# A change to a kernel

A Trainium2 kernel in raw Bass. Each change is traced through the code before it is run; then its result is given, and at the end why.

## The inputs

From the reference program:

~~~python
D_MODEL = 1024
BATCH = 1
SEQ = 256
DEPTH = 1
D_MIX = D_MODEL
MLA_HEADS = 8
MLA_NOPE = 64
MLA_ROPE = 32
MLA_V = 64
MLA_Q_RANK = 384
MLA_KV_RANK = 256
ROPE_BASE = 10000.0
MOBA_HEADS = 8
MOBA_HEAD_DIM = 64
MOBA_BLOCK = 256
MOBA_TOPK = 3
Q_BLOCK = 128
D_FF = 2816
FFN_RES = 0.5
EPS = 1e-6
NEG_INF = -1e30
IN_SPLITS = (MLA_Q_RANK, MLA_KV_RANK, MLA_ROPE,
             MOBA_HEADS * MOBA_HEAD_DIM, MOBA_HEADS * MOBA_HEAD_DIM, MOBA_HEADS * MOBA_HEAD_DIM)
D_IN = sum(IN_SPLITS)
D_CAT = MLA_HEADS * MLA_V + MOBA_HEADS * MOBA_HEAD_DIM
DEPTH_2 = 2
CHUNK = 64
N_MIXERS = 4
NORM_EPS = 1e-6
PLE_DIM = 256
SSD_D_INNER = 2 * D_MODEL
SSD_HEAD_DIM = 64
SSD_HEADS = SSD_D_INNER // SSD_HEAD_DIM
SSD_GROUPS = 4
SSD_HEADS_PER_GROUP = SSD_HEADS // SSD_GROUPS
SSD_STATE = 128
SSD_CONV = 4
SSD_CONV_DIM = SSD_D_INNER + 2 * SSD_GROUPS * SSD_STATE
SSD_IN_DIM = SSD_D_INNER + SSD_CONV_DIM + SSD_HEADS
RET_HEADS = 4
RET_QK_DIM = D_MODEL // RET_HEADS
DIFF_HEADS = 8
def setup_inputs(seed=0):
    out = dict(first_inputs(seed))
    for name, value in second_inputs(seed + 1).items():
        if name != "x":
            out[name + "_2"] = value
    return out
def setup_inputs(seed=0):
    import zlib
    import numpy as np
    out = dict(_drawn_inputs(seed))
    spreads = {}
    factors = {'ffn1_norm': 4.05,
     'mix_norm': 4.4,
     'mla_q_norm': 8.0,
     'mla_kv_norm': 8.0,
     'ffn2_norm': 5.013,
     'ffn_norm_2': 5.385,
     'ple_norm_2': 5.606,
     'ret_norm_2': 3.23}
    for name, (base, spread) in spreads.items():
        noise = np.random.default_rng([zlib.crc32(name.encode()), seed]).standard_normal(out[name].shape)
        drawn = base * np.exp(spread * noise) if base else spread * noise
        out[name] = __import__('jax').numpy.asarray(drawn.astype(out[name].dtype))
    for name, factor in factors.items():
        out[name] = (out[name] * factor).astype(out[name].dtype)
    return out
~~~

## The kernel

This version passes the check below. Parts that the changes do not touch are left out, as marked.

~~~python
from contextlib import ExitStack
import numpy as np
import concourse.bass as bass
from concourse import mybir
ALU = mybir.AluOpType
ACT = mybir.ActivationFunctionType
AX_X = mybir.AxisListType.X
F32 = mybir.dt.float32
F32R = mybir.dt.float32r
I32 = mybir.dt.int32
U32 = mybir.dt.uint32
P = 128
S = 256
NT = S // P
D = 1024
KD = D // P
# ... lines 17 to 19 left out
BANK = 512
# ... lines 21 to 24 left out
HIGHS = 3
AHEAD = 2
Q_RANK, KV_RANK, ROPE, HALF = 384, 256, 32, 16
NOPE, VD, HD, HEADS = 64, 64, 64, 8
# ... lines 29 to 31 left out
SOFT_RING = 3
TRI = 3 * P
DI = 2048
SSD_HEADS, SSD_GROUPS, SSD_P = 32, 4, 64
HEADS_OF_GROUP = SSD_HEADS // SSD_GROUPS
SSD_RING = 4
TURN_BANKS = ((0, 1, 6, 7, 2, 3, 4, 5), (0, 1, 4, 5, 6, 7, 2, 3))
CONV_DIM = DI + 2 * SSD_GROUPS * P
# ... lines 40 to 45 stand in the diff
ROWS = NT * PEER_HEADS
# ... lines 47 to 49 left out
C_ID, C_TRI, C_STRI = 0, 128, 256
# ... lines 51 to 59 left out
V_QN, V_KVN, V_DTB, V_ALOG, V_SKIP, V_END = 0, 384, 640, 672, 704, 736
# ... lines 61 to 66 stand in the diff
U_SSD = 1 + CONV_PAIRS + 8 + 8
U_PEER = 1 + 8
U_PLE = 4 + 1
# ... lines 70 to 73 left out
A_SSD = A_FFN2 + U_FFN
A_PEER0 = A_SSD + U_SSD
A_PLE0 = A_PEER0 + U_PEER
A_RET = A_PLE0 + U_PLE
A_PEER1 = A_RET + U_RET
A_PLE1 = A_PEER1 + U_PEER
# ... lines 80 to 110 left out
def build(nc, x, pos_row, pos_col, consts_d, ret_consts_d, vecs_d, gains_d, gain_cols_d, wide_d, units_d, conv_d, pt_d, uv0, uv1, out):
    with ExitStack() as ctx:
        def sb(name, shape, dt=F32):
            return ctx.enter_context(nc.sbuf_tensor(name, shape, dt))
        def sem(name):
            return ctx.enter_context(nc.semaphore(name))
# ... lines 117 to 120 left out
        bank = [ctx.enter_context(nc.psum_tensor(f"bank{i}", [P, BANK], F32)) for i in range(8)]
        h = sb("h", [P, NT, D])
        xn = sb("xn", [P, NT, D])
        xT = (sb("xT_hi", [P, KD, S], F32R),
              sb("xT_lo", [P, KD, S], F32R))
# ... lines 126 to 128 left out
        gain_col = sb("gain_col", [P, len(T_OF), KD])
# ... lines 130 to 132 left out
        vecs = sb("vecs", [P, V_END])
# ... lines 134 to 143 left out
        ident = consts[:, C_ID:C_ID + P]
# ... lines 145 to 153 left out
        def region(offsets, name, *dims, place=arena):
            size = int(np.prod(dims))
            at = offsets[0]
            offsets[0] += size
            assert offsets[0] <= ARENA, (name, offsets[0])
            flat = place[:, at:at + size]
            if len(dims) == 1:
                return flat
            letters = "abcd"[:len(dims)]
            return flat.rearrange(f"p ({' '.join(letters)}) -> p {' '.join(letters)}",
                                  **{k: v for k, v in zip(letters[1:], dims[1:])})
        def parts(offsets, name, *dims):
            return [region(offsets, f"{name}_{part}", *dims, place=arena_rounded) for part in ("hi", "lo")]
        at = [0]
# ... lines 168 to 190 left out
        at = [at_k]
# ... lines 192 to 195 left out
        at = [at_soft]
# ... lines 197 to 209 left out
        at = [0]
# ... lines 211 to 219 left out
        cb = region(at, "cb", SSD_GROUPS, TRI)
        cumT = parts(at, "cumT", TRI)
        one_hot = region(at, "one_hot", P, place=arena_rounded)
        later = region(at, "later", P, place=arena_rounded)
# ... lines 224 to 229 stand in the diff
        at = [0]
# ... lines 231 to 233 left out
        rgate = region(at, "rgate", NT, DI)
# ... lines 235 to 238 left out
        decay = ret_consts[:, R_DECAY:R_DECAY + RET_HEADS * TRI].rearrange("p (h c) -> p h c", c=TRI)
        ret_cos = ret_consts[:, R_COS:R_COS + S]
        ret_sin = ret_consts[:, R_SIN:R_SIN + S]
# ... lines 242 to 247 stand in the diff
        cand = region(at, "cand", 2, TOPK, TOPK)
        hot = region(at, "hot", 2, TOPK, TOPK)
        diag = region(at, "diag", DIAGS, P)
        keys = wide[:, :].rearrange("p (r k) -> p r k", k=KEYS)
# ... lines 252 to 259 stand in the diff
        sel_s = sb("sel_s", [P, TOPK])
# ... lines 261 to 278 left out
        pt_loaded = sem("pt_loaded")
# ... lines 280 to 282 left out
        lw_used = sem("lw_used")
# ... lines 284 to 289 left out
        h_ready = sem("h_ready")
# ... lines 291 to 296 left out
        xT_dve = sem("xT_dve")
# ... lines 298 to 329 left out
        attn_ready = sem("attn_ready")
# ... lines 331 to 336 stand in the diff
        dt_log = sem("dt_log")
        a_ready = sem("a_ready")
        cum_done = sem("cum_done")
        cum_ready = sem("cum_ready")
# ... lines 341 to 345 left out
        z_ready = sem("z_ready")
        skip_ready = sem("skip_ready")
        xdt_ready = sem("xdt_ready")
        cb_done = sem("cb_done")
        cb_ready = sem("cb_ready")
        seg_done = sem("seg_done")
        e_ready = sem("e_ready")
# ... lines 353 to 365 left out
        rg_ready = sem("rg_ready")
# ... lines 367 to 373 left out
        score_act = sem("score_act")
# ... lines 375 to 379 left out
        slot_free = sem("slot_free")
# ... lines 381 to 385 left out
        pT_high = sem("pT_high")
        pT_low = sem("pT_low")
# ... lines 388 to 460 left out
        def _(act):
            n_act = [0]
            def link(ins):
                n_act[0] += 1
                ins.then_inc(act_order, 1)
                act.wait_ge(act_order, n_act[0])
            def copy(o, i):
                return nc.scalar.activation(o, i, ACT.Copy)
# ... lines 469 to 475 left out
            def split(last):
                for u in range(units_split[0], min(last, UNITS)):
                    if u not in WHOLE:
                        high_part(u)
                units_split[0] = max(units_split[0], min(last, UNITS))
            def multiplied(n, ahead=AHEAD):
                split(n + ahead)
                act.wait_ge(lw_used, n)
            def load_gain(n):
                act.dma_start(gain[:, ROW_OF[n] % 2, :], gains_d[ROW_OF[n]].partition_broadcast(P)).then_inc(gain_loaded[ROW_OF[n] % 2], 16)
            def square_root_table(i):
                nc.scalar.activation(warm[:, i:i + 1], ident[:, 0:1], ACT.Sqrt)
            def norm(n, ahead=0):
# ... lines 489 to 499 left out
                if n in T_OF:
                    for b in range(4):
# ... lines 502 to 508 stand in the diff
                first = (A_FFN1, A_FFN2)[f]
                def silu(j, i=0):
                    act.wait_ge(lw_used, i * 12 + (first + (3 * j + 1 if j else 2)))
                    for ft in range(2):
                        nc.scalar.activation(sg[:, j % 2, ft, :], bank[2 * (j % 2) + ft][:, 0:S], ACT.Silu).then_inc(silu_done, 1)
# ... lines 514 to 530 left out
            def attention():
# ... lines 532 to 577 left out
                def probT_copy(g):
# ... lines 579 to 581 left out
                    copy(probT[:, g % SOFT_RING, :], bank[2 + g % 2][:, 0:TRI]).then_inc(pT_ready, 1)
# ... lines 583 to 588 left out
                for b in range(4):
                    act.wait_ge(catT_done, b + 1)
                    copy(xT[0][:, 2 * b:2 * b + 2, :], bank[b][:, :].rearrange("p (k s) -> p k s", s=S)).then_inc(catT_act, 1)
# ... lines 592 to 595 left out
            def group_turn(m):
                dst = (yT, roT)[m]
                for i in range(8):
                    act.wait_ge(yT_done, 8 * m + i + 1)
                    copy(dst[0][:, 2 * i:2 * i + 2, :], bank[TURN_BANKS[m][i]][:, :].rearrange("p (k s) -> p k s", s=S)).then_inc(yT_act, 1)
                split((A_PEER0, A_PEER1)[m] + 3)
# ... lines 602 to 608 stand in the diff
                nc.scalar.activation(dts[:, 4], dts[:, 3], ACT.Ln).then_inc(dt_log, 1)
                def first_tap(i):
# ... lines 611 to 615 left out
                    for e in range(2):
                        c = 2 * i + e
                        nc.scalar.activation(conv_acc[:, i % 2, e, :], bank[i % 4][:, e * S:(e + 1) * S], ACT.Identity,
                                             bias=conv[:, c, 4:5], scale=conv[:, c, 3:4]).then_inc(conv_first, 1)
                def conv_silu(i):
# ... lines 621 to 627 left out
                    nc.scalar.activation(dst, conv_acc[:, i % 2], ACT.Silu).then_inc(conv_act, 1)
                def xs_copy(i):
                    act.wait_ge(xs_done, i + 1)
                    copy(xs[:, :, 2 * P * i:2 * P * (i + 1)], bank[4 + i % 2][:, :].rearrange("p (t n) -> p t n", t=NT)).then_inc(xs_ready, 1)
                for i in range(CONV_PAIRS + 2):
                    if i < CONV_PAIRS:
                        first_tap(i)
                    if 1 <= i <= CONV_PAIRS:
# ... lines 636 to 648 stand in the diff
                        act.wait_ge(cum_ready, 1)
# ... lines 650 to 657 stand in the diff
                        if g or t:
                            act.wait_ge(grp_squared, 2 * g + t)
                        nc.scalar.activation(xn[:, 0, 0:GROUP], y[:, t, g * GROUP:(g + 1) * GROUP], ACT.Square,
                                             accum_out=gss[:, t, g:g + 1]).then_inc(grp_squared, 1)
# ... lines 662 to 673 stand in the diff
                group_turn(0)
            def retention():
# ... lines 676 to 700 stand in the diff
                    multiplied(first + 1 + i + 1, min(AHEAD, max(EARLY_HEADS - i - 1, 0)))
                    if i >= 2:
                        act.wait_ge(score_done, 8 * layer + i - 1)
                    copy(pqT[:, i % 2], bank[4 + i % 2][:, :].rearrange("p (k s) -> p k s", s=S)).then_inc(pq_act, 1)
                def scores(i):
                    act.wait_ge(score_done, 8 * layer + i + 1)
                    src = bank[6 + i % 2][:, :].rearrange("p (t k) -> p t k", t=NT)
                    for t in ((slice(0, NT),) if i < 7 else (slice(0, 1), slice(1, 2))):
                        dst = score[:, 0:ROWS, :].rearrange("p (t r) k -> p t r k", t=NT)[:, t, i, :]
                        copy(dst, src[:, t, :]).then_inc(score_act, 1)
                def softmax_exp(row):
                    act.wait_ge(sel_ready, row + (layer * (ROWS + 1) + 1))
# ... lines 713 to 718 left out
                def two_rows(row, i, late):
                    for par in range(2):
                        for k in range(TOPK):
                            if (par, k) in late:
                                split(first + 1 + late[par, k] + 1)
                            act.wait_ge(dot_done, i * (2 * TOPK) + ((layer * ROWS + row + par) * TOPK + k + 1))
# ... lines 725 to 728 left out
                            for (r, slot), head in late.items():
                                if at == min(r * TOPK + slot + 2, 2 * TOPK - 1):
                                    queries(head)
                                if at == min(r * TOPK + slot + 4, 2 * TOPK - 1):
                                    scores(head)
                for tile in range(NT):
# ... lines 735 to 749 stand in the diff
            act.dma_start(consts[:, :], consts_d).then_inc(consts_loaded, 16)
            act.dma_start(gain_col[:, :, :], gain_cols_d).then_inc(gain_col_loaded, 16)
            act.dma_start(pos_i[:, 0:S], pos_row.partition_broadcast(P)).then_inc(pos_loaded, 16)
            act.dma_start(pos_i[:, S:], pos_col).then_inc(pos_loaded, 16)
            act.dma_start(vecs[:, :], vecs_d.partition_broadcast(P)).then_inc(vecs_loaded, 16)
# ... lines 755 to 782 left out
        def _(dve):
            n_dve = [0]
            V = nc.vector
            def link(ins):
                n_dve[0] += 1
                ins.then_inc(dve_order, 1)
                dve.wait_ge(dve_order, n_dve[0])
# ... lines 790 to 795 left out
            def split(last):
                for u in range(units_split[0], min(last, UNITS)):
                    if u not in WHOLE:
                        low_part(u)
                units_split[0] = max(units_split[0], min(last, UNITS))
            def multiplied(n):
                split(n + AHEAD)
                dve.wait_ge(lw_used, n)
# ... lines 804 to 806 left out
            def norm(n, ahead=0):
                for t in range(NT):
                    dve.wait_ge(squared, NT * n + t + 1)
                    V.tensor_scalar(ms[:, t:t + 1], ss[:, t:t + 1], 1.0 / D, EPS, ALU.mult, ALU.add).then_inc(mean_ready, 1)
# ... lines 811 to 821 left out
                if n in T_OF:
                    if n == N_FFN1:
                        dve.wait_ge(gain_col_loaded, 16)
                    for b in range(4):
# ... lines 826 to 832 stand in the diff
                    wait_gain(dve, n)
# ... lines 834 to 836 left out
            def add_to_h(sources, scale=None, last=True):
                for i, (b, t, c) in enumerate(sources):
                    part = h[:, t, c:c + BANK]
# ... lines 840 to 843 left out
                    if last and (i + 1 == len(sources) or sources[i + 1][1] != t):
                        ins.then_inc(h_ready, 1)
            def ffn(f):
                first = (A_FFN1, A_FFN2)[f]
# ... lines 848 to 987 left out
            def group_norm(m, g, src, gate):
# ... lines 989 to 992 left out
                for t in range(NT):
                    part = src[:, t, g * GROUP:(g + 1) * GROUP]
# ... lines 995 to 999 left out
            def group_out(m):
                dst = (yT, roT)[m]
                for i in range(8):
                    dve.wait_ge(yT_act, 8 * m + i + 1)
                    low_of(dst, slice(2 * i, 2 * i + 2), bank[TURN_BANKS[m][i]][:, :]).then_inc(yT_dve, 1)
                for c in range(2):
                    multiplied((A_PEER0, A_PEER1)[m] - 4 * (1 - c))
# ... lines 1007 to 1016 stand in the diff
                dve.wait_ge(dt_one, 1)
                link(V.scalar_tensor_tensor(rest, one, -1.0, e, ALU.add, ALU.subtract))
# ... lines 1019 to 1023 left out
                V.scalar_tensor_tensor(a, dt, -1.0, ssd_a[:, :].unsqueeze(1).to_broadcast([P, NT, SSD_HEADS]), ALU.mult, ALU.mult).then_inc(a_ready, 1)
                def cums():
# ... lines 1026 to 1035 left out
                    ins.then_inc(cum_ready, 1)
                V.tensor_copy(one_hot, ident)
                V.tensor_copy(later, maskT[:, 0:P])
                for i in range(CONV_PAIRS):
                    split(A_SSD + 1 + i + 1 + AHEAD)
                    dve.wait_ge(conv_first, 2 * (i + 1))
                    for tap in range(1, 4):
# ... lines 1043 to 1046 left out
                                                         ALU.mult, ALU.add)
# ... lines 1048 to 1065 stand in the diff
                        V.tensor_tensor(part, part, z[:, t, g * GROUP:(g + 1) * GROUP], ALU.mult).then_inc(y_gated, 1)
                for i in range(SSD_HEADS):
                    if i == 0:
                        dve.wait_ge(cb_ready, SSD_GROUPS)
                    dve.wait_ge(e_ready, i + 1)
                    if i >= SSD_RING:
# ... lines 1072 to 1085 stand in the diff
                group_out(0)
            def retention():
                dve.wait_ge(ret_loaded, 16)
                for i in range(8):
                    multiplied(A_RET + i + 1)
                    src = bank[i % 4][:, :].rearrange("p (e s) -> p e s", s=S)
# ... lines 1092 to 1095 left out
                    V.tensor_tensor(dst[:, 2 * (i % 4), :], by_cos[:, 0, :], by_sin[:, 1, :], ALU.subtract)
                    V.tensor_tensor(dst[:, 2 * (i % 4) + 1, :], by_sin[:, 0, :], by_cos[:, 1, :], ALU.add).then_inc(rotated, 1)
# ... lines 1098 to 1121 stand in the diff
                dve.wait_ge(ro_done, i + 1)
                for t in range(NT):
                    V.tensor_copy(ro[:, t, i * RET_V:(i + 1) * RET_V], bank[(6, 7, 2, 3)[2 * (i % 2) + t]][:, :]).then_inc(ro_ready, 1)
            def peer(layer):
# ... lines 1126 to 1128 left out
                dve.wait_ge(score_act, 9 * layer + 1)
                CHOICE = 28
                def pick(row, par):
                    def step(ins):
# ... lines 1133 to 1195 left out
                def two_rows(first, i, late):
                    tile = first // PEER_HEADS
                    for par in range(2):
# ... lines 1199 to 1203 left out
                        for k in range(TOPK):
                            slot = k % SLOTS
                            dve.wait_ge(row_landed[slot], i * 64 + 16 * (layer * ROWS * 2 + 2 * row + k // SLOTS + 1))
# ... lines 1207 to 1221 left out
                for tile in range(NT):
# ... lines 1223 to 1242 stand in the diff
            attention()
# ... lines 1244 to 1260 left out
        def _(pe):
            unit = [0]
            def mm(o, lhsT, rhs, start, stop, **more):
                return nc.tensor.matmul(o, lhsT, rhs, start=start, stop=stop, **more)
            arriving = [None]
            def next_unit(u=None, i=0):
                if u is None:
                    while unit[0] in WHOLE:
                        unit[0] += 1
                    u = unit[0]
                    unit[0] += 1
                no = SPLIT_NO[u]
                pe.wait_ge(lo_ready, i * 12 + (no + 1))
                return w_hi[:, no % HIGHS, :], w_lo[:, u % RING, :]
            def product(o, lhsT, rhs, start, stop, **more):
                mm(o, lhsT[0], rhs[0], start, False, **more)
                mm(o, lhsT[0], rhs[1], False, False, **more)
                return mm(o, lhsT[1], rhs[0], False, stop, **more)
# ... lines 1279 to 1281 left out
            def both(parts, *at):
                return [a[at] for a in parts]
            def norm(n):
                for t in range(NT):
# ... lines 1286 to 1292 stand in the diff
                arriving[0] = (xT_dve, 4 * T_OF[n])
            ALL = slice(None)
            def turned_pair(outs, src, u=None, i=0):
                w = [a.rearrange("p (k n) -> p k n", k=KD) for a in next_unit(u, i)]
                for e in range(2):
                    for k in range(KD):
                        if e == 0:
                            arrived(k)
                        ins = product(outs[e], both(w, ALL, k, slice(e * P, (e + 1) * P)), both(src, ALL, k, ALL), k == 0, k == KD - 1)
                arriving[0] = None
# ... lines 1303 to 1309 stand in the diff
                    for k in range(n):
                        arrived(at_k + k)
# ... lines 1312 to 1319 stand in the diff
                def gate_up(u, j, i=0):
                    for g in range(2):
# ... lines 1322 to 1329 left out
                        ins.then_inc(lw_used, 1)
# ... lines 1331 to 1426 left out
            def group_out(m, src, srcT):
# ... lines 1428 to 1435 left out
                for c in range(2):
                    if c == 0:
# ... lines 1438 to 1443 stand in the diff
                    for t in range(NT):
                        mm(bank[7][:, t * SSD_HEADS:(t + 1) * SSD_HEADS], tri, a[:, t, :], True, True)
# ... lines 1446 to 1458 left out
                for i in range(CONV_PAIRS):
                    if i >= 4:
# ... lines 1461 to 1490 stand in the diff
                    mm(o[:, :].rearrange("p (a c) -> p a c", c=S)[:, :, 0:P], one_hot, later.unsqueeze(1).to_broadcast([P, 2, P]),
                       False, True).then_inc(seg_done, 1)
                def outputs(i):
                    g, e = i // HEADS_OF_GROUP, i % HEADS_OF_GROUP
                    pe.wait_ge(w_ready, i + 1)
                    if e == 0 and g >= 2:
                        pe.wait_ge(y_gated, 2 * (g - 1))
                    o = [bank[2 + 2 * (g % 2) + t][:, e * SSD_P:(e + 1) * SSD_P] for t in range(NT)]
                    v = [xdt[:, t, i * SSD_P:(i + 1) * SSD_P] for t in range(NT)]
                    mm(o[0], ww[:, i % SSD_RING, 0:P], v[0], True, True)
# ... lines 1501 to 1511 stand in the diff
                    if i >= 4:
                        pe.wait_ge(rotated, i - 3)
                    turned_pair(halves(bank[i % 4]), xT)
                for c in range(4):
                    if c >= 2:
                        pe.wait_ge(rv_act, c - 1)
# ... lines 1518 to 1527 stand in the diff
                    if i >= 2:
                        pe.wait_ge(rsd_ready, i - 1)
                    for a, n in ((0, S), (P, P)):
                        o = bank[4 + i % 2][:, 2 * a:2 * a + n]
                        for e in range(2):
                            ins = mm(o, rkT[:, 2 * i + e, a:a + P], rqT[:, 2 * i + e, a:], e == 0, e == 1)
# ... lines 1534 to 1541 stand in the diff
                    v = [rv[:, t, i * RET_V:(i + 1) * RET_V] for t in range(NT)]
                    mm(o[0], rsd[:, i % 2, 0:P], v[0], True, True)
                    mm(o[1], rsd[:, i % 2, P:S], v[0], True, False)
                    mm(o[1], rsd[:, i % 2, S:], v[1], False, True).then_inc(ro_done, 1)
# ... lines 1546 to 1553 stand in the diff
                for b in range(4):
                    ins = mm(bank[b][:, :], zeros, consts[:, 0:BANK], True, True)
                    ins.then_inc(slot_free, SLOTS // 4)
            def peer(layer):
                pe.wait_ge(lw_used, (A_PEER0, A_PEER1)[layer] + 1)
                def scores(i):
                    pe.wait_ge(pq_act, 8 * layer + i + 1)
                    if i >= 2:
                        pe.wait_ge(score_act, 9 * layer + i - 1)
# ... lines 1563 to 1570 left out
                def two_rows(row, i, late):
                    tile = row // PEER_HEADS
                    for par in range(2):
                        for k in range(TOPK):
                            if (par, k) in late:
                                turned_pair(halves(bank[4 + late[par, k] % 2]), xT)
                            pe.wait_ge(diag_ready, i * (2 * TOPK) + ((layer * ROWS + row + par) * TOPK + k + 1))
# ... lines 1578 to 1580 left out
                            ins.then_inc(slot_free, 1)
                            at = par * TOPK + k
                            for (r, slot), head in late.items():
                                if at == min(r * TOPK + slot + 3, 2 * TOPK - 1):
# ... lines 1585 to 1595 stand in the diff
            norm(N_MIX)
# ... lines 1597 to 1601 left out
            peer_start(N_PEER0)
# ... lines 1603 to 1616 stand in the diff
        k = 0
        for n in kts:
            part = k_tiles[k:k + n, :, a:a + step].transpose(1, 0, 2).reshape(P, -1)
            yield np.pad(part, ((0, 0), (0, UNIT - part.shape[1])))
            k += n
def kernel(**inputs):
# ... lines 1623 to 1626 left out
    def add(w, first, last, step, kts):
        units.extend(blocks(w, first, last, step, kts))
    def peer_units(layer):
# ... lines 1630 to 1637 stand in the diff
            if j < PAIRS:
                add(gate[:, 2 * P * j:2 * P * (j + 1)], 0, 2 * P, 2 * P, (KD,))
# ... lines 1640 to 1665 left out
    mix, ffn, ple = v["mix_norm_2"], v["ffn_norm_2"], v["ple_norm_2"]
# ... lines 1667 to 1690 left out
~~~

## The check

Each version is built for the chip and then run in the instruction-level simulator with its race detector on. The run must end, and the outputs must be finite and agree with the reference within bounds. A version can fail by a data race, a semaphore race, a deadlock, NaN or inf, wrong values, a read of memory that it has not written, or a refusal by the build. The simulator fills memory that was never written with NaN and refuses most reads of bytes that still belong to an earlier tile.

## Change 1, to the kernel above

~~~diff
--- before.py
+++ after.py
@@ -40,6 +40,17 @@
 CONV_PAIRS = CONV_DIM // (2 * P)
 X_PAIRS = DI // (2 * P)
 GROUP = DI // SSD_GROUPS
+Z_EARLY = 4
+Z_STEP_OF_HEAD, Z_DONE_AT, step = {}, {}, Z_EARLY
+for head in range(SSD_HEADS):
+    if step < SSD_GROUPS * KD and head - 1 not in Z_DONE_AT:
+        Z_STEP_OF_HEAD[head] = step
+        step += 1
+        if step % KD == 0:
+            Z_DONE_AT[head] = step // KD - 1
+assert step == SSD_GROUPS * KD
+SPLIT_AT_HEAD = {max(head - 4, 1): z_step // 4 for head, z_step in Z_STEP_OF_HEAD.items() if z_step % 4 == 0 and z_step >= 8}
+SPLIT_AT_HEAD.update({27: 8, 29: 9})
 RET_HEADS, RET_V = 4, 512
 PEER_HEADS, KEYS, TOPK = 8, 128, 16
 SLOTS = 8
@@ -61,6 +72,7 @@
 (N_FFN1, N_MIX, N_FFN2, N_FINAL1, N_SSD, N_PEER0, N_PLE0, N_RET, N_PEER1, N_PLE1, N_FINAL) = range(11)
 T_OF = {n: i for i, n in enumerate((N_FFN1, N_MIX, N_FFN2, N_SSD, N_PEER0, N_PLE0, N_RET, N_PEER1, N_PLE1))}
 ROW_OF = {n: i for i, n in enumerate((N_FINAL1, N_PEER0, N_PEER1, N_FINAL))}
+TURN_BANK = {n: 0 if n in (N_PLE0, N_PLE1) else 4 for n in T_OF}
 H_OF = {N_MIX: 1, N_FFN2: 2, N_FINAL1: 3, N_PEER0: 4, N_PLE0: 5, N_RET: 6, N_PEER1: 7, N_PLE1: 8, N_FINAL: 9}
 U_FFN = 3 * PAIRS
 U_MIX = 3 + 4 + 2 + 2 + 1 + 4
@@ -224,6 +236,7 @@
         dts = region(at, "dts", 10, NT, SSD_HEADS)
         suffix = region(at, "suffix", SSD_HEADS)
         ssd_a = region(at, "ssd_a", SSD_HEADS)
+        dt_turned = region([0], "dt_turned", S)
         ee = region([0], "ee", SSD_RING, TRI)
         ww = region([at_conv], "ww", SSD_RING, TRI)
         yT = parts([at_xs], "yT", 16, S)
@@ -242,6 +255,7 @@
         roT = parts([0], "roT", 16, S)
         at = [0]
         rows_uv = region(at, "rows_uv", SLOTS, 2 * D)
+        pT = parts([at[0]], "pT", 2, S)
         pqT = region(at, "pqT", 2, 2, S)
         score = region(at, "score", ROWS + 1, 2 * KEYS)
         st = region(at, "st", 2, 2, KEYS)
@@ -252,8 +266,7 @@
         at = [0]
         ple_gate = region(at, "ple_gate", NT, D)
         ple_mul = region(at, "ple_mul", NT, D)
-        pt_whole = region(at, "pt_whole", 2, S)
-        pT = parts(at, "pT", 2, S)
+        pt_whole = vecs[:, 0:2 * S].rearrange("p (k s) -> p k s", s=S)
         top_v = sb("top_v", [P, 2, TOPK])
         top_i = sb("top_i", [P, 2, TOPK], U32)
         top_f = sb("top_f", [P, 2, TOPK])
@@ -331,6 +344,8 @@
         catT_done = sem("catT_done")
         catT_act = sem("catT_act")
         catT_dve = sem("catT_dve")
+        dt_moved = sem("dt_moved")
+        dt_back = sem("dt_back")
         dt_abs = sem("dt_abs")
         dt_exp = sem("dt_exp")
         dt_one = sem("dt_one")
@@ -502,7 +517,7 @@
                         act.wait_ge(turned, 4 * T_OF[n] + b + 1)
                         for e in range(2):
                             k = 2 * b + e
-                            ins = nc.scalar.activation(xT[0][:, k, :], bank[4 + b][:, e * S:(e + 1) * S], ACT.Identity,
+                            ins = nc.scalar.activation(xT[0][:, k, :], bank[TURN_BANK[n] + b][:, e * S:(e + 1) * S], ACT.Identity,
                                                        scale=gain_col[:, T_OF[n], k:k + 1])
                         ins.then_inc(xT_act, 1)
             def ffn(f):
@@ -602,7 +617,8 @@
             def ssd():
                 act.wait_ge(vecs_loaded, 16)
                 nc.scalar.activation(ssd_a[:, :], vecs[:, V_ALOG:V_ALOG + SSD_HEADS], ACT.Exp)
-                split(A_SSD + 2 + AHEAD)
+                multiplied(A_SSD + 2)
+                copy(dt_turned[0:SSD_HEADS, :], bank[6][0:SSD_HEADS, 0:S]).then_inc(dt_moved, 1)
                 act.wait_ge(dt_abs, 1)
                 nc.scalar.activation(dts[:, 2], dts[:, 1], ACT.Exp, scale=-1.0).then_inc(dt_exp, 1)
                 act.wait_ge(dt_one, 1)
@@ -636,13 +652,9 @@
                         conv_silu(i - 1)
                     if 2 <= i < X_PAIRS + 2:
                         xs_copy(i - 2)
-                for c in range(4):
-                    multiplied(A_SSD + 1 + CONV_PAIRS + 2 * (c + 1))
-                    for t in range(NT):
-                        nc.scalar.activation(z[:, t, c * BANK:(c + 1) * BANK], bank[2 * (c % 2) + t][:, :], ACT.Silu).then_inc(z_ready, 1)
                 for g in range(SSD_GROUPS):
                     act.wait_ge(cb_done, g + 1)
-                    copy(cb[:, g, :], bank[4 + g][:, 0:TRI]).then_inc(cb_ready, 1)
+                    copy(cb[:, g, :], bank[2 + g][:, 0:TRI]).then_inc(cb_ready, 1)
                 def decay_of(i):
                     act.wait_ge(seg_done, i + 1)
                     if i == 0:
@@ -650,8 +662,12 @@
                     if i >= SSD_RING:
                         act.wait_ge(w_ready, i - SSD_RING + 1)
                     for b, bias in enumerate((dts[:, 8, 0, i:i + 1], suffix[:, i:i + 1], dts[:, 8, 1, i:i + 1])):
-                        ins = nc.scalar.activation(ee[:, i % SSD_RING, b * P:(b + 1) * P], bank[(0, 1, 6, 7)[i % SSD_RING]][:, b * P:(b + 1) * P], ACT.Exp, bias=bias)
+                        ins = nc.scalar.activation(ee[:, i % SSD_RING, b * P:(b + 1) * P], bank[i % 2][:, b * P:(b + 1) * P], ACT.Exp, bias=bias)
                     ins.then_inc(e_ready, 1)
+                def gate(c):
+                    act.wait_ge(lw_used, A_SSD + 1 + CONV_PAIRS + 2 * (c + 1))
+                    for t in range(NT):
+                        nc.scalar.activation(z[:, t, c * BANK:(c + 1) * BANK], bank[6 + t][:, :], ACT.Silu).then_inc(z_ready, 1)
                 def squares(g):
                     for t in range(NT):
                         act.wait_ge(y_gated, 2 * g + t + 1)
@@ -662,12 +678,15 @@
                 for i in range(SSD_HEADS):
                     decay_of(i)
                     g, e = i // HEADS_OF_GROUP - 1, i % HEADS_OF_GROUP
-                    if i < HIGHS:
-                        split(A_PEER0 - 8 + i + 1)
+                    if i in SPLIT_AT_HEAD:
+                        split(A_SSD + 1 + CONV_PAIRS + SPLIT_AT_HEAD[i] + 1)
+                    if i in Z_DONE_AT:
+                        gate(Z_DONE_AT[i])
                     if g >= 0 and e == 4:
                         squares(g)
                     if g >= 0 and e == 5:
                         group_root(0, g)
+                split(A_PEER0 - 8 + HIGHS)
                 square_root_table(N_FINAL + 1)
                 squares(SSD_GROUPS - 1)
                 group_root(0, SSD_GROUPS - 1)
@@ -676,25 +695,29 @@
                 for c in range(4):
                     multiplied(A_RET + 8 + 2 * (c + 1))
                     copy(rv[:, 0, c * BANK:(c + 1) * BANK], bank[4 + 2 * (c % 2)][:, :]).then_inc(rv_act, 1)
-                for c in range(4):
-                    multiplied(A_RET + 16 + 2 * (c + 1))
-                    for t in range(NT):
-                        nc.scalar.activation(rgate[:, t, c * BANK:(c + 1) * BANK], bank[2 * (c % 2) + t][:, :], ACT.Silu).then_inc(rg_ready, 1)
-                split(A_RET + 24 + HIGHS)
-                square_root_table(N_FINAL + 2)
-                for i in range(RET_HEADS):
+                def squares(i):
                     for t in range(NT):
                         act.wait_ge(ro_ready, 2 * i + t + 1)
                         act.wait_ge(grp_squared, 8 + 2 * i + t)
                         nc.scalar.activation(xn[:, 0, 0:RET_V], ro[:, t, i * RET_V:(i + 1) * RET_V], ACT.Square,
                                              accum_out=gss[:, t, i:i + 1]).then_inc(grp_squared, 1)
                     group_root(1, i)
+                for i in range(RET_HEADS):
+                    multiplied(A_RET + 16 + 2 * (i + 1))
+                    for t in range(NT):
+                        nc.scalar.activation(rgate[:, t, i * BANK:(i + 1) * BANK], bank[t][:, :], ACT.Silu).then_inc(rg_ready, 1)
+                    if i >= 1:
+                        squares(i - 1)
+                split(A_RET + 24 + HIGHS)
+                square_root_table(N_FINAL + 2)
+                squares(RET_HEADS - 1)
                 group_turn(1)
             def peer_keys(layer):
                 first = (A_PEER0, A_PEER1)[layer]
                 act.wait_ge(lw_loaded[first % RING], 16 * (first // RING + 1))
                 act.wait_ge(lw_used, first)
                 copy(wide[:, :], lw[:, first % RING, :]).then_inc(lw_used, 1)
+                act.dma_start(pt_whole, pt_d[:, layer]).then_inc(pt_loaded, 16)
             def peer(layer):
                 first = (A_PEER0, A_PEER1)[layer]
                 def queries(i):
@@ -735,15 +758,14 @@
                     peer_rows(act, tile, two_rows)
                     if tile == 0:
                         split((A_PLE0, A_PLE1)[layer] + HIGHS)
-                act.wait_ge(slot_free, (layer + 1) * (ROWS * TOPK + SLOTS))
-                act.dma_start(pt_whole[:, :, :], pt_d[:, layer]).then_inc(pt_loaded, 16)
+                        act.wait_ge(pt_loaded, 16 * (layer + 1))
+                        copy(pT[0], pt_whole).then_inc(pT_high, 1)
                 if layer == 0:
+                    act.wait_ge(slot_free, ROWS * TOPK + SLOTS)
                     act.dma_start(ret_consts[:, :], ret_consts_d).then_inc(ret_loaded, 16)
             def ple(layer):
-                act.wait_ge(pt_loaded, 16 * (layer + 1))
-                copy(pT[0], pt_whole[:, :, :]).then_inc(pT_high, 1)
                 for c in range(2):
-                    multiplied((A_PLE0, A_PLE1)[layer] + 2 * (c + 1))
+                    multiplied((A_PLE0, A_PLE1)[layer] + 1 + 2 * (c + 1))
                     for t in range(NT):
                         nc.scalar.activation(ple_gate[:, t, c * BANK:(c + 1) * BANK], bank[2 * c + t][:, :], ACT.Sigmoid).then_inc(pg_ready, 1)
                 split((A_PLE0, A_PLE1)[layer] + U_PLE + AHEAD)
@@ -826,7 +848,7 @@
                         dve.wait_ge(xT_act, 4 * T_OF[n] + b + 1)
                         for e in range(2):
                             k = 2 * b + e
-                            ins = V.scalar_tensor_tensor(xT[1][:, k, :], bank[4 + b][:, e * S:(e + 1) * S], gain_col[:, T_OF[n], k:k + 1],
+                            ins = V.scalar_tensor_tensor(xT[1][:, k, :], bank[TURN_BANK[n] + b][:, e * S:(e + 1) * S], gain_col[:, T_OF[n], k:k + 1],
                                                          xT[0][:, k, :].bitcast(F32), ALU.mult, ALU.subtract)
                         ins.then_inc(xT_dve, 1)
                 if n in T_OF and n in ROW_OF:
@@ -1007,10 +1029,11 @@
                     add_to_h([(2 * c + t, t, c * BANK) for t in range(NT)], last=c == 1)
             def ssd():
                 raw, mag, e, one, log, rest, inv, dt, ncum, a = (dts[:, i] for i in range(10))
-                multiplied(A_SSD + 2)
+                split(A_SSD + 2 + AHEAD)
+                dve.wait_ge(dt_back, 1)
                 dve.wait_ge(vecs_loaded, 16)
                 for t in range(NT):
-                    link(V.tensor_tensor(raw[:, t, :], bank[6 + t][:, 0:SSD_HEADS], vecs[:, V_DTB:V_DTB + SSD_HEADS], ALU.add))
+                    link(V.tensor_tensor(raw[:, t, :], bank[7][:, t * SSD_HEADS:(t + 1) * SSD_HEADS], vecs[:, V_DTB:V_DTB + SSD_HEADS], ALU.add))
                 V.scalar_tensor_tensor(mag, raw, -1.0, raw, ALU.mult, ALU.max).then_inc(dt_abs, 1)
                 dve.wait_ge(dt_exp, 1)
                 V.tensor_scalar(one, e, 1.0, None, ALU.add).then_inc(dt_one, 1)
@@ -1048,18 +1071,18 @@
                         if tap < 3:
                             link(ins)
                     ins.then_inc(conv_done, 1)
-                    if i == 2:
+                    if i == 4:
                         cums()
                 dve.wait_ge(xs_ready, X_PAIRS)
                 for t in range(NT):
                     V.tensor_tensor(xdt[:, t, :].rearrange("p (h c) -> p h c", c=SSD_P), xs[:, t, :].rearrange("p (h c) -> p h c", c=SSD_P),
                                     dt[:, t, :].unsqueeze(2).to_broadcast([P, SSD_HEADS, SSD_P]), ALU.mult).then_inc(xdt_ready, 1)
-                split(A_PEER0 - 8)
+                split(A_SSD + 1 + CONV_PAIRS + AHEAD)
                 def gate_y(g):
                     dve.wait_ge(w_used, HEADS_OF_GROUP * (g + 1))
+                    dve.wait_ge(z_ready, NT * (g + 1))
                     if g == 0:
                         dve.wait_ge(skip_ready, NT)
-                        dve.wait_ge(z_ready, 8)
                     for t in range(NT):
                         part = y[:, t, g * GROUP:(g + 1) * GROUP]
                         link(V.tensor_tensor(part, bank[2 + 2 * (g % 2) + t][:, :], part, ALU.add))
@@ -1072,14 +1095,15 @@
                         dve.wait_ge(w_used, i - SSD_RING + 1)
                     V.tensor_tensor(ww[:, i % SSD_RING, :], ee[:, i % SSD_RING, :], cb[:, i // HEADS_OF_GROUP, :], ALU.mult).then_inc(w_ready, 1)
                     g, e = i // HEADS_OF_GROUP - 1, i % HEADS_OF_GROUP
-                    if 1 <= i <= HIGHS:
-                        split(A_PEER0 - 8 + i)
+                    if i in SPLIT_AT_HEAD:
+                        split(A_SSD + 1 + CONV_PAIRS + SPLIT_AT_HEAD[i] + 1)
                     if g >= 0 and e == 3:
                         gate_y(g)
                     if g >= 0 and e == 5:
                         group_mean(0, g)
                     if g >= 0 and e == 6:
                         group_norm(0, g, y, None)
+                split(A_PEER0 - 8 + HIGHS)
                 gate_y(SSD_GROUPS - 1)
                 group_mean(0, SSD_GROUPS - 1)
                 group_norm(0, SSD_GROUPS - 1, y, None)
@@ -1098,24 +1122,22 @@
                 for c in range(4):
                     multiplied(A_RET + 8 + 2 * (c + 1))
                     V.tensor_copy(rv[:, 1, c * BANK:(c + 1) * BANK], bank[5 + 2 * (c % 2)][:, :]).then_inc(rv_dve, 1)
-                split(A_RET + 24)
                 for i in range(RET_HEADS):
                     dve.wait_ge(rs_done, i + 1)
                     if i >= 2:
                         dve.wait_ge(ro_done, i - 1)
                     V.tensor_tensor(rsd[:, i % 2, :], bank[4 + i % 2][:, 0:TRI], decay[:, i, :], ALU.mult).then_inc(rsd_ready, 1)
-                    if i < HIGHS:
-                        split(A_RET + 24 + i + 1)
+                    split(A_RET + 16 + 2 * (i + 1) + (AHEAD if i < RET_HEADS - 1 else HIGHS))
                     if i >= 1:
                         ret_out(i - 1)
-                    if i == 2:
-                        dve.wait_ge(rg_ready, 8)
                     if i >= 2:
                         group_mean(1, i - 2)
+                        dve.wait_ge(rg_ready, NT * (i - 1))
                         group_norm(1, i - 2, ro, rgate)
                 ret_out(RET_HEADS - 1)
                 for i in range(RET_HEADS - 2, RET_HEADS):
                     group_mean(1, i)
+                    dve.wait_ge(rg_ready, NT * (i + 1))
                     group_norm(1, i, ro, rgate)
                 group_out(1)
             def ret_out(i):
@@ -1223,20 +1245,23 @@
                     peer_rows(dve, tile, two_rows)
                     if tile == 0:
                         split((A_PLE0, A_PLE1)[layer] + HIGHS)
+                        dve.wait_ge(pT_high, layer + 1)
+                        V.tensor_tensor(pT[1], pt_whole, pT[0].bitcast(F32), ALU.subtract).then_inc(pT_low, 1)
                     dve.wait_ge(slot_free, (layer + 1) * SLOTS + (layer * NT + tile + 1) * PEER_HEADS * TOPK)
                     add_to_h([(2 * tile + c, tile, c * BANK) for c in range(2)])
             def ple(layer):
-                dve.wait_ge(pT_high, layer + 1)
-                V.tensor_tensor(pT[1], pt_whole[:, :, :], pT[0].bitcast(F32), ALU.subtract).then_inc(pT_low, 1)
-                multiplied((A_PLE0, A_PLE1)[layer] + U_PLE)
+                first = (A_PLE0, A_PLE1)[layer]
                 for c in range(2):
+                    split(first + U_PLE + c * AHEAD)
                     dve.wait_ge(pg_ready, 4 * layer + 2 * (c + 1))
+                    part = slice(c * BANK, (c + 1) * BANK)
                     for t in range(NT):
-                        part = ple_mul[:, t, c * BANK:(c + 1) * BANK]
-                        ins = V.tensor_tensor(part, bank[4 + 2 * c + t][:, :], ple_gate[:, t, c * BANK:(c + 1) * BANK], ALU.mult)
-                link(ins)
-                for t in range(NT):
-                    V.tensor_tensor(h[:, t, :], h[:, t, :], ple_mul[:, t, :], ALU.add).then_inc(h_ready, 1)
+                        ins = V.tensor_tensor(ple_mul[:, t, part], bank[4 + 2 * c + t][:, :], ple_gate[:, t, part], ALU.mult)
+                    link(ins)
+                    for t in range(NT):
+                        ins = V.tensor_tensor(h[:, t, part], h[:, t, part], ple_mul[:, t, part], ALU.add)
+                        if c == 1:
+                            ins.then_inc(h_ready, 1)
             norm(N_FFN1, A_FFN1 + AHEAD)
             ffn(0)
             norm(N_MIX)
@@ -1286,7 +1311,7 @@
                     pe.wait_ge(normed, 2 * n + t + 1)
                     for b in range(4):
                         for k in range(2):
-                            ins = nc.tensor.transpose(bank[4 + b][:, k * S + t * P:k * S + (t + 1) * P],
+                            ins = nc.tensor.transpose(bank[TURN_BANK[n] + b][:, k * S + t * P:k * S + (t + 1) * P],
                                                       xn[:, t, (2 * b + k) * P:(2 * b + k + 1) * P], ident)
                         if t == 1:
                             ins.then_inc(turned, 1)
@@ -1303,7 +1328,10 @@
                 ins.then_inc(lw_used, 1)
             def halves(b):
                 return b[:, 0:S], b[:, S:2 * S]
-            def rows(outs, src, kts, width):
+            def rows(*layer):
+                for _ in row_steps(*layer):
+                    pass
+            def row_steps(outs, src, kts, width):
                 K, at_k = sum(kts), 0
                 for n in kts:
                     w = [a[:, 0:n * width].rearrange("p (k n) -> p k n", n=width) for a in next_unit()]
@@ -1312,8 +1340,10 @@
                         for o, t, a, b in outs:
                             ins = product(o, both(src, ALL, at_k + k, slice(t * P, (t + 1) * P)), both(w, ALL, k, slice(a, b)),
                                           at_k + k == 0, at_k + k == K - 1)
+                        if k == n - 1:
+                            ins.then_inc(lw_used, 1)
+                        yield
                     at_k += n
-                    ins.then_inc(lw_used, 1)
                 arriving[0] = None
             def ffn(f):
                 first = (A_FFN1, A_FFN2)[f]
@@ -1438,6 +1468,16 @@
                         arriving[0] = (yT_dve, 8 * m)
                     rows([(bank[2 * c + t][:, :], t, 0, BANK) for t in range(NT)], srcT, (4, 4, 4, 4), BANK)
             def ssd():
+                def steps():
+                    w = [a[:, 0:KD * SSD_HEADS].rearrange("p (k n) -> p k n", k=KD) for a in next_unit()]
+                    for k in range(KD):
+                        ins = product(bank[6][0:SSD_HEADS, 0:S], both(w, ALL, k, ALL), both(xT, ALL, k, ALL), k == 0, k == KD - 1)
+                    ins.then_inc(lw_used, 1)
+                    pe.wait_ge(dt_moved, 1)
+                    for t in range(NT):
+                        ins = nc.tensor.transpose(bank[7][:, t * SSD_HEADS:(t + 1) * SSD_HEADS], dt_turned[0:SSD_HEADS, t * P:(t + 1) * P],
+                                                  ident[0:SSD_HEADS, 0:SSD_HEADS])
+                    ins.then_inc(dt_back, 1)
                 def cums():
                     pe.wait_ge(a_ready, 1)
                     a = dts[:, 9]
@@ -1461,30 +1501,34 @@
                         pe.wait_ge(conv_done, i - 3)
                     turned_pair(halves(bank[i % 4]), xT)
                     if i == 0:
-                        rows([(bank[6 + t][:, 0:SSD_HEADS], t, 0, SSD_HEADS) for t in range(NT)], xT, (8,), SSD_HEADS)
+                        steps()
                     if i == 4:
                         cums()
                     if 2 <= i < X_PAIRS + 2:
                         xs_turn(i - 2)
                 pe.wait_ge(conv_done, CONV_PAIRS)
-                for c in range(4):
-                    if c >= 2:
-                        pe.wait_ge(z_ready, 2 * (c - 1))
-                    rows([(bank[2 * (c % 2) + t][:, :], t, 0, BANK) for t in range(NT)], xT, (4, 4), BANK)
+                def gates():
+                    for c in range(SSD_GROUPS):
+                        if c >= 1:
+                            pe.wait_ge(z_ready, NT * c)
+                        yield from row_steps([(bank[6 + t][:, :], t, 0, BANK) for t in range(NT)], xT, (4, 4), BANK)
+                gate_steps = gates()
+                pe.wait_ge(cum_ready, 1)
+                for _ in range(Z_EARLY):
+                    next(gate_steps)
                 pe.wait_ge(conv_act, CONV_PAIRS)
                 pe.wait_ge(xs_ready, X_PAIRS)
                 pe.wait_ge(cum_ready, 1)
                 for g in range(SSD_GROUPS):
                     B, C = bc[:, g, :], bc[:, SSD_GROUPS + g, :]
-                    mm(bank[4 + g][:, 0:S], B[:, 0:P], C, True, True)
-                    mm(bank[4 + g][:, S:TRI], B[:, P:S], C[:, P:S], True, True).then_inc(cb_done, 1)
-                pe.wait_ge(z_ready, 8)
+                    mm(bank[2 + g][:, 0:S], B[:, 0:P], C, True, True)
+                    mm(bank[2 + g][:, S:TRI], B[:, P:S], C[:, P:S], True, True).then_inc(cb_done, 1)
                 pe.wait_ge(cb_ready, SSD_GROUPS)
                 pe.wait_ge(xdt_ready, NT)
                 def segments(i):
-                    if i >= SSD_RING:
-                        pe.wait_ge(e_ready, i - SSD_RING + 1)
-                    o = bank[(0, 1, 6, 7)[i % SSD_RING]]
+                    if i >= 2:
+                        pe.wait_ge(e_ready, i - 1)
+                    o = bank[i % 2]
                     head = one_hot[0:SSD_HEADS, i:i + 1].to_broadcast([SSD_HEADS, P])
                     for part in range(2):
                         mm(o[:, 0:TRI], head, cumT[part][0:SSD_HEADS, :], part == 0, False)
@@ -1501,11 +1545,14 @@
                     mm(o[1], ww[:, i % SSD_RING, P:S], v[0], True, False)
                     ins = mm(o[1], ww[:, i % SSD_RING, S:], v[1], False, True)
                     ins.then_inc(w_used, 1)
-                for i in range(SSD_HEADS + 2):
+                for i in range(SSD_HEADS + 1):
                     if i < SSD_HEADS:
                         segments(i)
-                    if i >= 2:
-                        outputs(i - 2)
+                    if i in Z_STEP_OF_HEAD:
+                        next(gate_steps)
+                    if i >= 1:
+                        outputs(i - 1)
+                assert next(gate_steps, None) is None
                 group_out(0, y, yT)
             def retention():
                 for i in range(8):
@@ -1518,10 +1565,6 @@
                         pe.wait_ge(rv_dve, c - 1)
                     rows([(bank[4 + 2 * (c % 2) + t][:, :], t, 0, BANK) for t in range(NT)], xT, (4, 4), BANK)
                 pe.wait_ge(rotated, 8)
-                for c in range(4):
-                    if c >= 2:
-                        pe.wait_ge(rg_ready, 2 * (c - 1))
-                    rows([(bank[2 * (c % 2) + t][:, :], t, 0, BANK) for t in range(NT)], xT, (4, 4), BANK)
                 pe.wait_ge(rv_act, 4)
                 pe.wait_ge(rv_dve, 4)
                 def scores(i):
@@ -1534,8 +1577,6 @@
                     ins.then_inc(rs_done, 1)
                 def outputs(i):
                     pe.wait_ge(rsd_ready, i + 1)
-                    if i == 1:
-                        pe.wait_ge(rg_ready, 8)
                     if i >= 2:
                         pe.wait_ge(ro_ready, 2 * (i - 1))
                     o = [bank[(6, 7, 2, 3)[2 * (i % 2) + t]][:, :] for t in range(NT)]
@@ -1546,8 +1587,12 @@
                 for i in range(RET_HEADS + 1):
                     if i < RET_HEADS:
                         scores(i)
+                        if i >= 1:
+                            pe.wait_ge(rg_ready, NT * i)
+                        rows([(bank[t][:, :], t, 0, BANK) for t in range(NT)], xT, (4, 4), BANK)
                     if i >= 1:
                         outputs(i - 1)
+                pe.wait_ge(rg_ready, NT * RET_HEADS)
                 group_out(1, ro, roT)
             def peer_start(n):
                 wait_h(pe, n, NT - 1)
@@ -1585,11 +1630,14 @@
                                     scores(head)
                 for tile in range(NT):
                     peer_rows(pe, tile, two_rows)
-            def ple(layer):
+                    if tile == 0:
+                        pe.wait_ge(score_act, 9 * (layer + 1))
+                        pe.wait_ge(pT_low, layer + 1)
+                        rows([(bank[4 + 2 * c + t][:, :], t, c * BANK, (c + 1) * BANK) for c in range(2) for t in range(NT)], pT, (2,), D)
+            def ple(n):
+                pe.wait_ge(xT_dve, 4 * T_OF[n] + 2)
                 for c in range(2):
                     rows([(bank[2 * c + t][:, :], t, 0, BANK) for t in range(NT)], xT, (4, 4), BANK)
-                pe.wait_ge(pT_low, layer + 1)
-                rows([(bank[4 + 2 * c + t][:, :], t, c * BANK, (c + 1) * BANK) for c in range(2) for t in range(NT)], pT, (2,), D)
             pe.wait_ge(consts_loaded, 16)
             norm(N_FFN1)
             ffn(0)
@@ -1603,14 +1651,14 @@
             norm(N_PEER0)
             peer(0)
             norm(N_PLE0)
-            ple(0)
+            ple(N_PLE0)
             norm(N_RET)
             retention()
             peer_start(N_PEER1)
             norm(N_PEER1)
             peer(1)
             norm(N_PLE1)
-            ple(1)
+            ple(N_PLE1)
 def blocks(w, first, last, step, kts):
     k_tiles = np.asarray(w).reshape(-1, P, w.shape[-1])
     for a in range(first, last, step):
@@ -1630,8 +1678,8 @@
         units.append(v["peer_keys_2"][layer].transpose(3, 0, 1, 2).reshape(P, -1))
         add(v["peer_w_q_2"][layer], 0, 2 * PEER_HEADS * KEYS, 2 * P, (KD,))
     def ple_units(layer):
+        add(v["ple_proj_2"][layer], 0, D, D, (2,))
         add(v["ple_gate_2"][layer], 0, D, BANK, (4, 4))
-        add(v["ple_proj_2"][layer], 0, D, D, (2,))
     def ffn_units(n):
         gate, up, down = (v[f"ffn{n}_w_{g}"][0] for g in ("gate", "up", "down"))
         for j in range(PAIRS + 1):
~~~

### Trace

1. Hunks in order.
 - Constants: `Z_EARLY`, `Z_STEP_OF_HEAD`, `Z_DONE_AT` and `SPLIT_AT_HEAD` spread the SSD gate product over the heads.
 - `TURN_BANK`: the PLE norms transpose into banks 0-3, the others into 4-7.
 - Buffers: `dt_turned` at arena 0; `pT` at the offset of `pqT`; `pt_whole` on `vecs[:, 0:512]`. Semaphores `dt_moved`, `dt_back`.
 - ACT ssd: dt copy from bank 6, `cb` from banks 2-5, decay from banks 0/1, `gate(c)` from banks 6/7.
 - ACT retention: gate Silu, then `squares(i - 1)`, in one loop. ACT peer/ple: the pt load and the high part of pT move earlier.
 - DVE: dt read from bank 7, `cums` at i == 4, splits by head, new retention splits, pT low part after tile 0, `ple` halved by c.
 - PE: `row_steps` generator, dt turned by transpose, gates interleaved in ssd and retention, PLE projection between peer tiles.
 - Host: `ple_units` puts the projection first.

2. dt path. PE writes `bank[6][0:32, 0:256]` in unit A_SSD+1 and increments `lw_used`. ACT runs `multiplied(A_SSD + 2)`, copies and increments `dt_moved`. PE waits 1, transposes [32,128] twice into `bank[7]` columns 0:64 and increments `dt_back`. DVE waits 1. Banks 4-7 were read by the norm, and pair 0 used every k of xT, so `xT_dve` had arrived. No cycle, and both banks are free.

3. SSD schedule by hand. Head 0 gets step 4, head 3 step 7 (`Z_DONE_AT[3]=0`), head 4 none, heads 5-12 steps 8-15 (done at 12), heads 14-21 steps 16-23, heads 23-30 steps 24-31. The assert holds. Splits: head 1→unit 2, 5→3, 10→4, 14→5, 19→6, 23→7, 27→8, 29→9. Unit 4 is first used at head 14 and split at head 10. With HIGHS = 3 its slot needs unit 1, consumed at head 3. Unit 8 at head 27 needs unit 5, consumed at head 21. ACT and DVE split at the same heads, before `group_root` and `group_mean`, so neither waits there for a later split of the other.

4. SSD banks. `cb` takes banks 2-5 after `conv_done` 12 and `xs_ready` 8. The heads' outputs reuse 2-5 after `cb_ready` 4. Segments use `bank[i % 2]` after `e_ready` i-1, which is head i-2's read. Gate chunk c waits `z_ready` 2c. Could the y transposes into banks 6/7 overtake `gate(3)`? PE's outputs(31) needed `w_ready` 32, hence `e_ready` 32, and ACT issues that after `gate(3)` of head 30. ScalarE is strict FIFO by the Trainium skill's TensorE page, and the needed increment hangs on a later ACT instruction. That access is ordered.

5. `gate_y(g)` waits `z_ready` 2(g+1): DVE head 11 needs ACT head 3, head 19 needs 12, head 27 needs 21, and the last needs 30. These are all met.

6. `pt_whole` covers vecs 0:512. The SSD vectors start at 640, so only the attention norms are overwritten. `pT` is 1024 words over `pqT`'s 1024. ACT's `scores` copies waited for `score_done` of every head within tile 0 (row 7 needs head 7), so PE has read `pqT`. `peer_rows` itself is left out. PE waits `score_act` 9(layer+1) before it fills banks 4-7. The unit order on the host matches.

7. PLE: PE waits `xT_dve` 4T+2 before banks 0/1 are overwritten. The arrivals for k up to 7 cover banks 2/3. The DVE splits to first+5, then first+7, match ACT's. No fault.

8. Retention, where ACT now mixes splits with group statistics. Let A = A_RET. After the rv loop both engines have split units below A+18.
 - ACT i=0: `multiplied(A+18)` splits below A+20, Silu 0.
 - ACT i=1: `multiplied(A+20)` splits below A+22, Silu 1, then `squares(0)`, ending in `group_root(1, 0)`.
 - ACT i=2: `multiplied(A+22)` splits below A+24. This is the first place where ACT makes high parts 22 and 23.
 - DVE i=0: rsd 0, split below A+20. DVE i=1: rsd 1, split below A+22, `ret_out(0)`.
 - DVE i=2: rsd 2, `split(A+16+6+AHEAD)` = below A+24, `ret_out(1)`, and only then `group_mean(1, 0)`.

9. Is PE able to bring both engines there? i=0: scores(0), rows on units 16, 17. i=1: `rg_ready` 2 comes from Silu 0, rows on 18, 19, outputs(0) with `rsd_ready` 1. So `ro_done` 1 lets `ret_out(0)` give `ro_ready` 2. i=2: scores(2) has `rsd_ready` 1, `rg_ready` 4 from Silu 1, rows on 20, 21, outputs(1). PE passes all of that, and DVE gets `rs_done` 3 and `ro_done` 1.

10. Does the pair then close a cycle? DVE's low part of unit A+22 must subtract the high part that ACT produces. PE relies on that, since `next_unit` waits only for `lo_ready` and then reads `w_hi` too. ACT has not issued that high part: it stands in `group_root(1, 0)`, which takes the root of the mean made by `group_mean(1, 0)`. The bodies of `low_part`, `group_root` and `group_mean` are left out. In the norm, the printed chain is `squared`, then DVE's `tensor_scalar` with `mean_ready`, and the SSD loop has the same sequence of squares, mean and root. On that reading ACT waits for DVE's mean, DVE stands before it in its split, and ACT's high part comes after the root.

11. Does any earlier call break it? The former version did `split(A_RET + 24 + HIGHS)` on ACT before any `squares`. That call now stands after the loop. `ahead` defaults to AHEAD = 2, so i=1 reaches exactly A+22. The units are gate weights that PE takes through `next_unit`, so they are not skipped as WHOLE. PE at i=3 needs units 22, 23 and joins the wait. Nothing printed opens the cycle, and it does not depend on timing.

12. Weighing: SSD, peer and PLE moves close by their waits. The forecast is a standstill in the first pass of `retention()`: ACT in `group_root(1, 0)`, DVE in the split below A+24. The remaining doubt is the unseen wait in `group_root`.

Verdict before the run: it deadlocks (chance of passing: 12 in 100).

### Result

The version deadlocked.

~~~text
DeadlockException: Deadlock detected!
simulate(): machine quiescent with 11 timeline(s) still parked — deadlock:
  Core 0: ACT waits for DVE, DVE waits for ACT.
  The program has branches, so an instruction said to be still to come may never run.
  Core 0: ACT is stuck at I-2195 (Activation, kernel.py:610): grp_mean (Sem191) is 4 and must be >= 5. DVE I-5289 (TensorScalarPtr, kernel.py:1009) would add 1, but comes 4 instructions after I-5282, where DVE is stuck; 3 more instructions would add to it.
  Core 0: DVE is stuck at I-5282 (TensorTensor, kernel.py:816): hi_ready (Sem116) is 146 and must be >= 147. ACT I-2198 (Activation, kernel.py:483) would add 1, but comes 2 instructions after I-2195, where ACT is stuck; 22 more instructions would add to it.
  Core 0: PE is stuck at I-12644 (EventSemaphore, just before kernel.py:1289): rg_ready (Sem200) is 4 and must be >= 6. ACT I-2203 (Activation, kernel.py:708) would add 1, but comes 6 instructions after I-2195, where ACT is stuck; 3 more instructions would 
~~~

## Trying a fix

Steps 8 to 10 found it: `grp_mean` 4 of 5 is `group_mean(1, 0)`, and `hi_ready` 146 of 147 is the next high part. The last pass has the same slip: DVE's `HIGHS` split precedes `group_mean(1, 2)`, whose root precedes ACT's `HIGHS` split.

~~~diff
--- before.py
+++ after.py
@@ -1128,5 +1128,4 @@
                         dve.wait_ge(ro_done, i - 1)
                     V.tensor_tensor(rsd[:, i % 2, :], bank[4 + i % 2][:, 0:TRI], decay[:, i, :], ALU.mult).then_inc(rsd_ready, 1)
-                    split(A_RET + 16 + 2 * (i + 1) + (AHEAD if i < RET_HEADS - 1 else HIGHS))
                     if i >= 1:
                         ret_out(i - 1)
@@ -1135,4 +1134,5 @@
                         dve.wait_ge(rg_ready, NT * (i - 1))
                         group_norm(1, i - 2, ro, rgate)
+                    split(A_RET + 16 + 2 * (i + 1) + AHEAD)
                 ret_out(RET_HEADS - 1)
                 for i in range(RET_HEADS - 2, RET_HEADS):
@@ -1140,4 +1140,5 @@
                     dve.wait_ge(rg_ready, NT * (i + 1))
                     group_norm(1, i, ro, rgate)
+                split(A_RET + 24 + HIGHS)
                 group_out(1)
             def ret_out(i):
~~~

DVE now issues `group_mean(1, i - 2)` before splitting the units that ACT reaches only after that root. PE's outputs in pass i need low parts below A_RET+18+2i, split by pass i-1, so `ret_out` can proceed. The last high part is awaited only after every mean. Risks are an unseen wait in `high_part` or `group_norm`, and a later fault in PEER1 or PLE1 that the deadlock hid. Passing is likely. Chance of passing: 85 in 100.

The patched version passed the check.

The pass confirms that the deadlock is gone; the patched version was not run on a chip. Both edits ran together, so neither is proven alone. The patch cures the fault and keeps the interleaved gates. It gives up DVE's splitting ahead of `ret_out`, the mean and the norm. The last pass, which the failing run never reached, would have broken earlier too: the `HIGHS` split also demanded units `A_RET + 24` and `A_RET + 25` before `group_mean(1, 1)`. The waits in `high_part` and `group_norm` stayed guesses.

## Why change 1 failed

Each stream waits in order for a semaphore that only a later instruction of the other raises; the rule comes from the code and the message. Before the change, ACT ran `split(A_RET + 24 + HIGHS)` ahead of every root in `retention()`, so no high part that DVE's loop wanted stood behind a mean. A chip would hang as well: the Trainium skill's page on debugging hangs lists unsatisfiable waits as a cause.

The trace in hindsight. The forecast was right. Steps 8 and 10 decided it, and they hold.

Step 11 is false in one detail: "needs units 22, 23 and joins the wait". PE stops earlier, at `pe.wait_ge(rg_ready, NT * i)`, before it asks for those units.

Step 10 rested on the left-out bodies of `group_root`, `group_mean` and `low_part`. The message settles both waits, `grp_mean` and `hi_ready`. The trace did not follow the same inversion at `i == 3`, which the patched version also removes.

To carry over. When two engines' loops mix weight splitting with a statistics handshake, list for each trip which unit each engine has split before each mean and root, and check that neither, before its own side of that handshake, demands a part that the other makes only after it.
